# A change to a kernel

A Trainium2 kernel in raw Bass. Each change is traced through the code before it is run; then its result is given, and at the end why.

## The inputs

From the reference program:

~~~python
D_MODEL = 1024
BATCH = 1
SEQ = 512
DEPTH = 1
MEM_LEN = 256
HEAD_DIM = 64
EPS = 1e-6
A_HEADS = 6
A_PATTERNS = ((128, 1), (512, 4), (2048, 16))
N_BUCKETS = 32
REL_MAX_DIST = 2048
B_HEADS = 4
B_KEY_DIM = 64
B_VAL_DIM = 96
B_CHUNK = 64
C_HEADS = 4
N_EXPERTS = 64
TOP_K = 8
N_GROUPS = 8
TOPK_GROUPS = 4
EXPERT_HIDDEN = 256
SHARED_HIDDEN = 256
ROUTED_SCALE = 2.5
MOE_BLOCK = 128
A_WIDTH = A_HEADS * HEAD_DIM
B_QK_WIDTH = B_HEADS * B_KEY_DIM
B_WIDTH = B_HEADS * B_VAL_DIM
C_WIDTH = C_HEADS * HEAD_DIM
N_BRANCHES = 3
IN_SPLITS = (A_WIDTH, A_WIDTH, A_WIDTH, B_QK_WIDTH, B_QK_WIDTH, B_WIDTH, B_WIDTH, C_WIDTH, N_BRANCHES * D_MODEL)
IN_WIDTH = sum(IN_SPLITS)
kernel_name = 'hybrid_dilated_hgrn2_memxattn_moe_block'
_drawn_inputs = setup_inputs
def setup_inputs(seed: int = 0) -> dict:
    key = jax.random.key(seed)
    ks = jax.random.split(key, 24)
    f32 = jnp.float32
    def nrm(k, shape, scale):
        return jax.random.normal(k, shape, f32) * scale
    def gain(k, shape):
        return 1.0 + 0.02 * jax.random.normal(k, shape, f32)
    L = DEPTH
    return {
        'x': nrm(ks[0], (BATCH, SEQ, D_MODEL), 1.0),
        'mem': nrm(ks[1], (BATCH, MEM_LEN, D_MODEL), 1.0),
        'attn_norm_g': gain(ks[2], (L, D_MODEL)),
        'w_in': nrm(ks[3], (L, D_MODEL, IN_WIDTH), D_MODEL ** -0.5),
        'q_norm_a': gain(ks[4], (L, HEAD_DIM)),
        'k_norm_a': gain(ks[5], (L, HEAD_DIM)),
        'rel_bias': nrm(ks[6], (N_BUCKETS, A_HEADS), 0.1),
        'lb_logits': nrm(ks[7], (DEPTH + 1, B_QK_WIDTH), 0.5),
        'out_norm_b': gain(ks[8], (L, B_WIDTH)),
        'mem_norm_g': gain(ks[9], (L, D_MODEL)),
        'w_mem_kv': nrm(ks[10], (L, D_MODEL, 2 * C_WIDTH), D_MODEL ** -0.5),
        'q_norm_c': gain(ks[11], (L, HEAD_DIM)),
        'k_norm_c': gain(ks[12], (L, HEAD_DIM)),
        'w_branch_a': nrm(ks[13], (L, A_WIDTH, D_MODEL), A_WIDTH ** -0.5),
        'w_branch_b': nrm(ks[14], (L, B_WIDTH, D_MODEL), B_WIDTH ** -0.5),
        'w_branch_c': nrm(ks[15], (L, C_WIDTH, D_MODEL), C_WIDTH ** -0.5),
        'w_out': nrm(ks[16], (L, D_MODEL, D_MODEL), D_MODEL ** -0.5),
        'ffn_norm_g': gain(ks[17], (L, D_MODEL)),
        'w_router': nrm(ks[18], (L, D_MODEL, N_EXPERTS), D_MODEL ** -0.5),
        'router_bias': nrm(ks[19], (L, N_EXPERTS), 0.01),
        'w_exp_up': nrm(ks[20], (L, N_EXPERTS, D_MODEL, 2 * EXPERT_HIDDEN), D_MODEL ** -0.5),
        'w_exp_down': nrm(ks[21], (L, N_EXPERTS, EXPERT_HIDDEN, D_MODEL), EXPERT_HIDDEN ** -0.5),
        'w_shared_up': nrm(ks[22], (L, D_MODEL, 2 * SHARED_HIDDEN), D_MODEL ** -0.5),
        'w_shared_down': nrm(ks[23], (L, SHARED_HIDDEN, D_MODEL), SHARED_HIDDEN ** -0.5),
    }
def setup_inputs(seed=0):
    import zlib
    import numpy as np
    out = dict(_drawn_inputs(seed))
    spreads = {}
    factors = {'q_norm_a': 3.409, 'mem_norm_g': 2.954, 'q_norm_c': 3.559}
    for name, (base, spread) in spreads.items():
        noise = np.random.default_rng([zlib.crc32(name.encode()), seed]).standard_normal(out[name].shape)
        drawn = base * np.exp(spread * noise) if base else spread * noise
        out[name] = __import__('jax').numpy.asarray(drawn.astype(out[name].dtype))
    for name, factor in factors.items():
        out[name] = (out[name] * factor).astype(out[name].dtype)
    return out
~~~

## The kernel

This version passes the check below. Parts that the changes do not touch are left out, as marked.

~~~python
from contextlib import ExitStack
import numpy as np
import concourse.bass as bass
from concourse import mybir
F32 = mybir.dt.float32
F32R = mybir.dt.float32r
I32 = mybir.dt.int32
U32 = mybir.dt.uint32
ALU = mybir.AluOpType
ACT = mybir.ActivationFunctionType
AX = mybir.AxisListType
P = 128
D, T, M = 1024, 512, 256
KD, NT, NM = D // P, T // P, M // P
HD = 64
AW, BK, BV, CW = 6 * HD, 4 * HD, 4 * 96, 4 * HD
VD = 96
EPS = 1e-6
LEVELS = 7
E, FH = 64, 256
# ... lines 21 to 23 left out
SPAN = T + P
QA, KA, VA, QB, IB, OG, QC, GATES = 0, 384, 768, 1152, 1664, 2048, 2432, 2688
A_PAIRS, C_PAIRS = 3, 2
UNITS = 2 * NT
EARLY = 3 * KD - (A_PAIRS + C_PAIRS) * UNITS // 2
ROWS = 96
DMA_ENGINES = 16
# ... lines 31 to 39 stand in the diff
SETS = E // PER
TO_INT = 12582912.0
def shape_constants():
# ... lines 43 to 46 left out
    d = T - 1 - np.arange(SPAN)
# ... lines 48 to 52 left out
    last = np.where(times > 0, np.log(np.maximum(times, 1)), MASKED)
# ... lines 54 to 65 left out
def up_at(n, j, first=False):
    return j if first and n == 0 else BLOCKS * n - 1 + j
def down_at(n, last=False):
# ... lines 69 to 75 left out
def build(nc, io, out, const, u_dram, table_dram, debug=None):
    ctx = ExitStack()
    with ctx:
        def sem(name):
            return ctx.enter_context(nc.semaphore(name))
# ... lines 81 to 84 left out
        def at(offset, *shape):
            return view(arena[:, offset:offset + int(np.prod(shape))], *shape)
        def take(*shape):
            offset = top[0]
            top[0] += int(np.prod(shape))
            assert top[0] <= words, top[0]
            return offset
        square_at = take(6, P)
# ... lines 93 to 99 stand in the diff
        small = at(take(320), 320)
        x_at = take(NT, D)
        x_tok = at(x_at, NT, D)
        hT_at = take(KD, T)
        bias_at = take(6, T)
        bias = at(bias_at, 6, T)
        ring_at = take(3, KD, T)
        gates_at = take(3 * KD, T)
        gates = at(gates_at, 3 * KD, T)
        qa_at, ka_at, va_at = take(NT, AW), take(NT, AW), take(NT, AW)
# ... lines 110 to 112 left out
        ib_at, og_at = take(NT, BV), take(NT, BV)
# ... lines 114 to 118 left out
        qkT = at(qkT_at, 2, T)
        logits_at = take(2, T)
        logits, probs, probsT = at(logits_at, 2, T), at(take(2, T), 2, T), at(take(2, T), 2, T)
# ... lines 122 to 178 left out
        lo_hot = rounded("lo_hot", gates_at + 4096, NT, E, DMA_ENGINES)
        half_words = 2 * SETS * SHARE * 3 * PER
# ... lines 181 to 192 stand in the diff
        hidT = rounded("hidT", logits_at + 2048 + 768, 2, 2, 2 * ROWS)
        hid = at(qa_at, 2, FH)
        e_tanh = at(qa_at + 512, 2, FH)
        e_act = at(qa_at + 1024, 2, FH)
        most = small[:, 308:309]
        most_i = small[:, 309:310].bitcast(I32)
        rel = small[:, 312:318]
        eps = small[:, 298:299]
        ps = [ctx.enter_context(nc.psum_tensor(f"bank{n}", [P, 512], F32)) for n in range(8)]
        c_in = [sem(f"const_in{n}") for n in range(12)]
        x_in = [sem(f"x_in{t}") for t in range(NT)]
        mem_in = sem("mem_in")
        front_in = [sem(f"front_in{s}") for s in range(2)]
        front_high, front_low, front_used = map(sem, ("front_high", "front_low", "front_used"))
        f_done, f_high, f_low, gains_done, gains_out = map(sem, ("f_done", "f_high", "f_low", "gains_done", "gains_out"))
        table_out, hankel_in = sem("table_out"), sem("hankel_in")
        x_squared, x_rooted, x_normed, mem_normed = map(sem, ("x_squared", "x_rooted", "x_normed", "mem_normed"))
        unit_done, unit_out = sem("unit_done"), sem("unit_out")
        v_step = sem("v_step")
        lb_in_exp, lb_exp = sem("lb_in_exp"), sem("lb_exp")
        f_exp, f_ready, q_tanh, log_ready = map(sem, ("f_exp", "f_ready", "q_tanh", "log_ready"))
        diff_ready, expo_ready, kq_ready = map(sem, ("diff_ready", "expo_ready", "kq_ready"))
        level_done, level_taken = sem("level_done"), sem("level_taken")
        inc_done, state_ready = sem("inc_done"), sem("state_ready")
        qk_summed, qk_rooted = sem("qk_summed"), sem("qk_rooted")
        o_summed, o_rooted, og_tanh, c_summed, c_rooted = map(sem, ("o_summed", "o_rooted", "og_tanh", "c_summed", "c_rooted"))
        staged, pair_done, pair_out = map(sem, ("staged", "pair_done", "pair_out"))
        qk_done, max_ready, exp_done, pT_done, pT_out, pv_done, y_done = map(
            sem, ("qk_done", "max_ready", "exp_done", "pT_done", "pT_out", "pv_done", "y_done"))
        gate_done, gate_tanh, gate_out = map(sem, ("gate_done", "gate_tanh", "gate_out"))
        x_again, s_down_in = sem("x_again"), sem("s_down_in")
        yT_done, yT_high, yT_low, mix_done, mix_taken, mixed, mixT_high, mixT_low = map(
            sem, ("yT_done", "yT_high", "yT_low", "mix_done", "mix_taken", "mixed", "mixT_high", "mixT_low"))
        x1_done, x1_ready, x1_squared, x1_rooted, u_ready = map(sem, ("x1_done", "x1_ready", "x1_squared", "x1_rooted", "u_ready"))
        u_stored, uT_done, uT_high, uT_low, router_high, router_low = map(
            sem, ("u_stored", "uT_done", "uT_high", "uT_low", "router_high", "router_low"))
        r_done, r_tanh, r_turned, picked_ready, place_done, routed = map(sem, ("r_done", "r_tanh", "r_turned", "picked_ready", "place_done", "routed"))
        s_up, s_tanhed, s_hidden, s_hidT_done, s_hidT_out, s_down, out_ready, out_stored = map(
            sem, ("s_up", "s_tanhed", "s_hidden", "s_hidT_done", "s_hidT_out", "s_down", "out_ready", "out_stored0"))
        out_stored = [out_stored, sem("out_stored1")]
        raw_in = [sem(f"raw_in{s}") for s in range(SLOTS)]
        high_done, low_done, block_used = sem("high_done"), sem("low_done"), sem("block_used")
        place_split, hot_ready, set_done, own_ready, folded, index_ready = map(
            sem, ("place_split", "hot_ready", "set_done", "own_ready", "folded", "index_ready"))
        gather_in = [sem(f"gather_in{n}") for n in range(2)]
# ... lines 238 to 245 stand in the diff
        def block_shape(w):
            if w < G0:
# ... lines 248 to 271 left out
        def one(e):
            return slice(e, e + 1) if isinstance(e, int) else bass.ds(e, 1)
# ... lines 274 to 289 left out
        def _(sp):
# ... lines 291 to 332 left out
            with sp.Fori(0, (B0 - G0) // 2 - 1) as i:
                for q in range(2):
                    sp.wait_ge(front_low, i * 2 + (G0 + q + 1))
# ... lines 336 to 340 left out
            sp.wait_ge(max_ready, A_PAIRS * UNITS)
# ... lines 342 to 353 left out
            sp.dma_start(s_down_w[:, :, :], w_sdn).then_inc(s_down_in, 16)
            up_src = io["w_exp_up"][0].rearrange("e (p j k) n -> p e j (k n)", p=P, j=2)
# ... lines 356 to 362 stand in the diff
                elif s < 6:
# ... lines 364 to 383 stand in the diff
                    store_rows(up_at(n, j, first), u)
                if not first or n:
                    load(dn_src[:, e - 1, :], down_at(n - 1), u)
                    store_rows(down_at(n - 1), u)
# ... lines 388 to 394 stand in the diff
            load_pass(0)
            sp.wait_ge(routed, 1)
            fullest = sp.value_load(most_i[0:1, 0:1], min_val=0, max_val=T)
            with sp.If(fullest > ROWS):
                with sp.Fori(1, PASSES) as r:
                    with sp.If(fullest > r * ROWS):
                        sp.wait_ge(index_ready, r + 1)
                        load_pass(r * (BLOCKS * E))
        @block.gpsimd
        def _(pool):
# ... lines 405 to 407 left out
            for n, name in enumerate(("q_norm_a", "k_norm_a", "q_norm_c", "k_norm_c")):
                for half in range(2):
                    pool.dma_start(gain_rows[16 + n:17 + n, half * HD:(half + 1) * HD], io[name]).then_inc(c_in[1], 16)
# ... lines 411 to 417 stand in the diff
            def wait_pass(semaphore, r, scale, plus):
                if isinstance(r, int):
                    pool.wait_ge(semaphore, plus)
                else:
                    pool.reg_mul(target, turn, scale)
                    pool.reg_add(target, target, plus)
                    pool.wait_ge(index_ready, 1)
                    pool.wait_ge(semaphore, target)
            def gather(e, r):
                if e >= 2:
                    wait_pass(gT_done, r, E, e - 1)
# ... lines 429 to 443 stand in the diff
                    gather(e, r)
                for e in range(E):
                    if e + 4 < E:
                        gather(e + 4, r)
# ... lines 448 to 466 stand in the diff
                return nc.scalar.activation(o, i, ACT.Copy, **kw)
            def high_block(w):
                if w >= S0:
                    act.wait_ge(*((mixed, KD) if w == S0 else (x1_done, 2 * NT)))
                elif w >= 2:
# ... lines 472 to 474 left out
            for t in range(NT):
                act.wait_ge(x_in[t], 16)
                nc.scalar.activation(xn[:, t, :], x_tok[:, t, :], ACT.Square,
                                     accum_out=small[:, t:t + 1]).then_inc(x_squared, 1)
# ... lines 479 to 486 left out
            def feature_major(f):
                act.wait_ge(f_done, f + 1)
                dst, src = (hT[0][:, f, :], ps[4 + f % 4][:, :]) if f < KD else (memT[0][:, f - KD, :], ps[4 + f % 4][:, 0:M])
                copy(dst, src, scale=gains[:, f:f + 1]).then_inc(f_high, 1)
# ... lines 491 to 493 left out
            for k in range(2):
                act.wait_ge(unit_done, k + 1)
                copy(table[0:6, k * T:min(SPAN, (k + 1) * T)], ps[k][0:6, 0:min(T, SPAN - k * T)]).then_inc(unit_out, 1)
# ... lines 497 to 530 left out
            def take_unit(kind, k):
                n = number[kind, k]
                bank = ps[n % 4]
# ... lines 534 to 544 left out
                else:
                    dst, width = token_major[kind]
# ... lines 547 to 576 left out
            nc.scalar.activation(small[:, 236:260], small[:, 212:236], ACT.Sqrt, bias=eps,
                                 scale=1.0 / HD).then_inc(c_rooted, 1)
# ... lines 579 to 591 left out
            def attention(i, dilated, last_pair=False):
                pairs = 0 if dilated else A_PAIRS
                n0 = i * UNITS + pairs * UNITS
                act.wait_ge(pair_done, i + (pairs + 1))
                copy(qkT[:, 0, :], ps[0][:, :], scale=gains[:, (16 if dilated else 18):(17 if dilated else 19)]).then_inc(pair_out, 1)
# ... lines 597 to 603 stand in the diff
                                         accum_out=small[:, 288 + j % 2:289 + j % 2]).then_inc(exp_done, 1)
                def gate_of(k):
                    gate(k, i * 4 + (pairs * 4 + EARLY + k + 1))
                def high_gates(q):
# ... lines 608 to 621 stand in the diff
                        high_gates(0)
                    elif j == 4:
                        gate_of(2)
                    elif j == 6:
                        gate_of(3)
# ... lines 627 to 648 left out
            def root_tokens(t):
                act.wait_ge(x1_ready, NT + t + 1)
                nc.scalar.activation(u_tok[:, t, :], x_tok[:, t, :], ACT.Square,
                                     accum_out=small[:, t:t + 1]).then_inc(x1_squared, 1)
# ... lines 653 to 670 left out
            for t in range(NT):
                act.wait_ge(s_up, t + 1)
                nc.scalar.activation(s_hid[:, t, :], up_bank(t)[:, 0:FH], ACT.Tanh, scale=0.5).then_inc(s_tanhed, 1)
            def shared():
                for t in range(NT):
# ... lines 676 to 679 left out
                    if t == 0:
                        high(0, 0, 0)
                    elif t == 2:
# ... lines 683 to 689 stand in the diff
                copy(high_part[k % HIGHS], raw[k % SLOTS]).then_inc(high_done, 1)
            def high_tokens(n, m):
# ... lines 692 to 695 left out
            def gate_tanh_of(n, m, used):
                act.wait_ge(block_used, used)
                nc.scalar.activation(e_tanh[0:ROWS, n % 2, :], ps[2 + 3 * (n % 2)][0:ROWS, 0:FH], ACT.Tanh,
                                     scale=0.5).then_inc(tanh_done, 1)
# ... lines 700 to 718 stand in the diff
                if ups:
                    high_tokens(n + 2, m + 2)
                if downs:
                    high(down_at(n + 1, last), u, round0)
            def expert_pass(m0, u0, rounds, between=None, r=0):
                if between:
                    between()
                else:
                    high(0, u0, rounds)
                    high(1, u0, rounds)
                high_tokens(0, m0)
                high(2, u0, rounds)
                high(3, u0, rounds)
                gate_tanh_of(0, m0, u0 + 2)
                high_tokens(1, m0 + 1)
                high(4, u0, rounds)
                for n in range(TURN):
                    expert(n, m0 + n, u0, rounds, start=n == 0)
                with act.Fori(1, E // TURN - 1) as g:
                    for n in range(TURN):
                        expert(n, m0 + (g * TURN + n), u0 + g * (BLOCKS * TURN), rounds + g * ROUNDS)
                last = E - TURN
                for n in range(TURN):
                    expert(n, m0 + (last + n), u0 + BLOCKS * last, rounds + last // TURN * ROUNDS, last=True)
                result(TURN - 1, m0 + (E - 1), u0 + BLOCKS * E)
            expert_pass(0, 0, 0, shared)
            fullest = act.value_load(most_i[0:1, 0:1], min_val=0, max_val=T)
# ... lines 746 to 750 left out
        def _(dve):
            v = nc.vector
            steps = [0]
            def then(ins):
                steps[0] += 1
                ins.then_inc(v_step, 1)
                dve.wait_ge(v_step, steps[0])
# ... lines 758 to 881 left out
            for c in range(NT - 1):
                dve.wait_ge(inc_done, c + 1)
                for b in range(2):
                    for hh in range(2):
                        rows = slice(hh * HD, (hh + 1) * HD)
# ... lines 887 to 910 left out
            def stage(i, dilated):
                q_src, k_src = (qa, ka) if dilated else (qc, kv)
                heads = 6 if dilated else 4
                roots = [(small[:, 116:140], small[:, 140:164]), (small[:, 260:276], small[:, 276:284])][not dilated]
                for which, (src, root) in enumerate(zip((q_src, k_src), roots)):
                    tiles = NM if which and not dilated else NT
                    o_v = staging[:, which, 0:tiles, :].rearrange("p t (h e) -> p t h e", e=HD)
                    for t in range(tiles):
                        s_v = src[:, t, bass.ds(i * P, P)].rearrange("p (h e) -> p h e", e=HD)
                        r_v = root[:, bass.ds(i * 2 + t * heads, 2)]
                        v.tensor_tensor(o_v[:, t], s_v, bcast(r_v.unsqueeze(2), P, 2, HD), ALU.mult).then_inc(staged, 1)
            def gate(h, which, done):
                dve.wait_ge(gate_tanh, done)
                v.tensor_scalar(gates[:, bass.ds(which, 1), :].rearrange("p a b -> p (a b)"), ps[6 + h % 2][:, :],
                                0.5, 0.5, ALU.mult, ALU.add).then_inc(gate_out, 1)
# ... lines 926 to 936 left out
            def attention(i, dilated, base, following):
                pairs = 0 if dilated else A_PAIRS
                n0 = i * UNITS + pairs * UNITS
                q_src = qa if dilated else qc
                k = [0]
                def then(ins):
                    k[0] += 1
                    ins.then_inc(v_step, 1)
                    dve.wait_ge(v_step, base + k[0])
                def low_gates(q, half):
                    dve.wait_ge(front_high, i * 2 + (pairs * 2 + G0 + EARLY // 2 + 2 + q + 1))
                    raw_part, high_part, low_part = (a[:, KD // 2 * half:KD // 2 * (half + 1), :]
                                                     for a in (raw_block(G0 + q), *split_block(G0 + q)))
                    return v.tensor_tensor(low_part, raw_part, high_part.bitcast(F32), ALU.subtract)
                def gate_of(k):
# ... lines 952 to 991 stand in the diff
            attention(A_PAIRS - 1, True, steps[0], (0, False))
            steps[0] += a_turn
            for i in range(C_PAIRS):
                assert attention(i, False, steps[0], (i + 1, False) if i + 1 < C_PAIRS else None) == c_turn
                steps[0] += c_turn
# ... lines 997 to 1006 left out
            for m in range(KD):
# ... lines 1008 to 1014 left out
                v.tensor_tensor(gates[:, KD + m, :], gates[:, KD + m, :], gates[:, 2 * KD + m, :], ALU.add).then_inc(mixed, 1)
# ... lines 1016 to 1154 left out
            def own_parts(r):
                dve.wait_ge(set_done, r + 1)
                for g, sets in ((0, 3), (3, 3), (6, 2)):
                    bank, c0 = set_bank(g)
                    src = view(bank[:, c0:c0 + sets * 144], sets, SHARE * 3, PER)
                    dst = own_part.rearrange("p k v (g e) -> p g (k v) e", e=PER)[:, g:g + sets]
                    last = v.tensor_tensor(dst, src, bcast(own[:, None, None, :], P, sets, SHARE * 3, PER), ALU.mult)
                last.then_inc(own_ready, 1)
# ... lines 1163 to 1175 stand in the diff
            def low_tokens(n, m):
                for half in range(2):
# ... lines 1178 to 1181 left out
            def hidden(n, m, e):
                bank = ps[2 + 3 * (n % 2)]
                dve.wait_ge(tanh_done, m + 1)
# ... lines 1185 to 1192 stand in the diff
                parts = hidT[:, n % 2, :, :]
                v.tensor_tensor(parts[:, 1], ps[3][:, 0:2 * ROWS], parts[:, 0].bitcast(F32), ALU.subtract).then_inc(hidT_low, 1)
                if ups:
                    low(up_at(n + 2, 0), u)
                    low(up_at(n + 2, 1), u)
                if downs:
                    hidden(n + 1, m + 1, e + 1)
                if ups:
# ... lines 1201 to 1203 left out
            def expert_pass(m0, u0, r=0):
                if isinstance(r, int):
                    split_place(0, -1.0)
                    gate_parts()
                    dve.wait_ge(u_stored, 16 * NT)
                    dve.wait_ge(uT_done, NT)
                    for t in range(NT):
                        engine_hot(t)
                    shared_hidden(0)
                    shared_hidden(1)
                    share_hot(0)
                    shared_hidden(2)
                    shared_hidden(3)
                    share_hot(1)
                    shared()
                else:
                    dve.wait_ge(block_used, r * (BLOCKS * E))
                    split_place(r, -float(ROWS))
                    for t in range(NT):
                        engine_hot(t)
                    share_hot(0)
                    share_hot(1)
                    own_parts(r)
                    read_deal(r)
                    low(0, u0)
                    low(1, u0)
                low_tokens(0, m0)
                low(2, u0)
                low(3, u0)
                hidden(0, m0, 0)
                low_tokens(1, m0 + 1)
                low(4, u0)
                for n in range(TURN):
                    expert(n, m0 + n, n, u0)
                with dve.Fori(1, E // TURN - 1) as g:
                    for n in range(TURN):
                        expert(n, m0 + (g * TURN + n), g * TURN + n, u0 + g * (BLOCKS * TURN))
                last = E - TURN
                for n in range(TURN):
                    expert(n, m0 + (last + n), last + n, u0 + BLOCKS * last, True)
            expert_pass(0, 0)
            fullest = dve.value_load(most_i[0:1, 0:1], min_val=0, max_val=T)
# ... lines 1246 to 1250 left out
        def _(pe):
            mm = nc.tensor.matmul
            tr = nc.tensor.transpose
# ... lines 1254 to 1264 left out
            def group(g, n):
                name, _, width = groups[g]
                tiles = tiles_of.get(name, NT)
                for kh in range(2):
                    pe.wait_ge(front_low, 2 * g + kh + 1)
                    weights = split_block(2 * g + kh)
                    for t in range(tiles):
                        bank = ps[(n + t) % 4]
# ... lines 1273 to 1277 left out
                        for kk in range(4):
                            k = 4 * kh + kk
                            if g == 0:
                                left, right = [w[:, kk, t * P:(t + 1) * P] for w in weights], [part[:, k, :] for part in hT]
                            else:
                                left = [part[:, k, t * P:(t + 1) * P] for part in (memT if name == "kv" else hT)]
                                right = [w[:, kk, :] for w in weights]
# ... lines 1285 to 1292 left out
            tr(ps[3][:, 0:24], gain_rows[0:24, :], ident[0:24, 0:24]).then_inc(gains_done, 1)
# ... lines 1294 to 1300 left out
            for kind, k in plan:
# ... lines 1302 to 1313 left out
                if kind == "level":
                    left, right = (kT, qT) if k == LEVELS else (kq[k % 2], kq[k % 2])
                    if k == 0:
# ... lines 1317 to 1331 stand in the diff
                    pe.wait_ge(level_taken, 4 * (LEVELS + 1))
                    for c in range(NT - 1):
                        for b in range(2):
                            last = mm(ps[4 + c][:, b * 2 * VD:(b + 1) * 2 * VD], kdT[:, b, c * P:(c + 1) * P],
# ... lines 1336 to 1338 left out
                bank = ps[n % 4]
# ... lines 1340 to 1367 left out
            def gate_step(h, kk, which, blocks):
                if kk == 0:
                    if h % 2 == 0:
                        pe.wait_ge(front_low, blocks)
# ... lines 1372 to 1381 left out
            def attention(i, dilated, last_pair=False):
                pairs = 0 if dilated else A_PAIRS
                n0 = i * UNITS + pairs * UNITS
# ... lines 1385 to 1388 left out
                def gate_steps():
                    for _ in range(fill.pop(0)):
                        k, kk = divmod(step[0], KD)
                        gate_step(k, kk, i * 4 + (pairs * 4 + EARLY + k), i * 2 + (pairs * 2 + G0 + EARLY // 2 + k // 2 + 1))
                        step[0] += 1
                pe.wait_ge(staged, (i * (2 * NT) if dilated else i * (NT + NM)) + (A_PAIRS * 2 * NT * (not dilated) + NT + k_tiles))
                for which, tiles in ((0, NT), (1, k_tiles)):
                    for t in range(tiles):
                        last = tr(ps[which][:, t * P:(t + 1) * P], staging[:, which, t, :], ident)
# ... lines 1398 to 1423 stand in the diff
                        pe.wait_ge(y_done, n0 + (j - 1))
# ... lines 1425 to 1433 stand in the diff
                attention(i, True)
            for i in range(C_PAIRS):
                attention(i, False, i == C_PAIRS - 1)
            pe.wait_ge(y_done, (A_PAIRS + C_PAIRS) * UNITS)
            pe.wait_ge(pT_out, (A_PAIRS + C_PAIRS) * UNITS)
# ... lines 1439 to 1445 left out
            for m in range(KD):
                if m % 2 == 0:
                    pe.wait_ge(front_low, B0 + m // 2 + 1)
# ... lines 1449 to 1572 left out
            def deal_sets(r):
# ... lines 1574 to 1576 left out
                else:
                    pe.wait_ge(y_ready, r * E)
                for g in range(SETS):
                    bank, c0 = set_bank(g)
# ... lines 1581 to 1584 left out
            def deal_fold(r):
# ... lines 1586 to 1589 left out
                last.then_inc(folded, 1)
            def transpose_tokens(n, m, turn):
                pe.wait_ge(gather_in[n % 2], turn * 16 + 16)
# ... lines 1593 to 1596 left out
            def up(n, m, u, first=False):
                pe.wait_ge(gT_low, m * 2 + 2)
                for j in range(2):
                    at_place = up_at(n, j, first)
                    pe.wait_ge(low_done, u + (at_place + 1))
                    both = [high_part[at_place % HIGHS], low_part[at_place % SLOTS]]
# ... lines 1603 to 1605 left out
                                        [part[:, kk, :] for part in both], k == 0, k == KD - 1)
                    last.then_inc(block_used, 1)
# ... lines 1608 to 1615 stand in the diff
                if not last_turn or n + 2 < TURN:
                    transpose_tokens(n + 2, m + 2, turn + (n + 2) // 2)
# ... lines 1618 to 1620 left out
                if not isinstance(m, int) or m >= 1:
                    pe.wait_ge(y_ready, m)
                both = [high_part[at_place % HIGHS], low_part[at_place % SLOTS]]
# ... lines 1624 to 1628 left out
            def expert_pass(m0, u0, pair0, r=0):
                if isinstance(r, int):
                    shared()
                else:
                    deal_sets(r)
                    deal_fold(r)
                transpose_tokens(0, m0, pair0)
                up(0, m0, u0, True)
                transpose_tokens(1, m0 + 1, pair0)
                for n in range(TURN):
                    expert(n, m0 + n, u0, pair0)
                with pe.Fori(1, E // TURN - 1) as g:
                    for n in range(TURN):
                        expert(n, m0 + (g * TURN + n), u0 + g * (BLOCKS * TURN), pair0 + g * (TURN // 2))
                last = E - TURN
                for n in range(TURN):
                    expert(n, m0 + (last + n), u0 + BLOCKS * last, pair0 + last // 2, True)
            expert_pass(0, 0, 0)
            fullest = pe.value_load(most_i[0:1, 0:1], min_val=0, max_val=T)
# ... lines 1648 to 1673 left out
~~~

## The check

Each version is built for the chip and then run in the instruction-level simulator with its race detector on. The run must end, and the outputs must be finite and agree with the reference within bounds. A version can fail by a data race, a semaphore race, a deadlock, NaN or inf, wrong values, a read of memory that it has not written, or a refusal by the build. The simulator fills memory that was never written with NaN and refuses most reads of bytes that still belong to an earlier tile.

## Change 1, to the kernel above

~~~diff
--- before.py
+++ after.py
@@ -31,9 +31,9 @@
 SHARE = ROWS // DMA_ENGINES
 PASSES = -(-T // ROWS)
 DEAL = 4
-TURN = 16
+TURN = 4
 BLOCKS = 3
-SLOTS, HIGHS = 16, 4
+SLOTS, HIGHS = 12, 6
 ROUNDS = BLOCKS * TURN // SLOTS
 NO_TOKEN = 4096.0
 PER = P // DMA_ENGINES
@@ -93,7 +93,6 @@
         square = at(square_at, 6, P)
         ident, flip, counting, before, ones, level = (square[:, n, :] for n in range(6))
         index = at(take(E), E).bitcast(U32)
-        late_index, early_mark = at(take(E), E).bitcast(U32), at(take(E), E)
         slot_w = at(take(E), E)
         gains = at(take(32), 32)
         lb = at(take(8), 8)
@@ -181,12 +180,11 @@
         hi_hot = [rounded(f"hi_hot{h}", o, 2 * SETS, SHARE * 3, PER)
                   for h, o in enumerate((bias_at, staging_at + 2 * D - half_words))]
         own_part = rounded("own_part", ib_at, SHARE, 3, E)
-        slot_at = ([ring_at + 2048 * n for n in (2, 3, 4, 5, 0, 1)] + [gates_at + 2048 * n for n in (0, 1, 4, 5, 2, 3)]
-                   + [ib_at, ib_at + 2048, x_at, x_at + 2048])
+        slot_at = ([ring_at + 2048 * n for n in (2, 3, 4, 5, 0, 1)] + [gates_at + 2048 * n for n in (0, 1, 4, 5, 2, 3)])
         raw = [at(o, 4, 512) for o in slot_at]
         low_part = [rounded(f"low{n}", o, 4, 512) for n, o in enumerate(slot_at)]
         high_part = [rounded(f"high{n}", o, 4, 512) for n, o in
-                     enumerate((ka_at, ka_at + 2048, hT_at, hT_at + 2048))]
+                     enumerate((ka_at, ka_at + 2048, hT_at, hT_at + 2048, ib_at, ib_at + 2048))]
         gathered = at(staging_at, 2, D)
         y_out = at(logits_at, 2, D)
         gatheredT = rounded("gatheredT", bias_at, 2, 2, KD, ROWS)
@@ -238,8 +236,7 @@
         gT_done, gT_high, gT_low = map(sem, ("gT_done", "gT_high", "gT_low"))
         tanh_done, act_ready, hid_ready, hidT_done, hidT_high, hidT_low = map(
             sem, ("tanh_done", "act_ready", "hid_ready", "hidT_done", "hidT_high", "hidT_low"))
-        y_ready = sem("y_ready")
-        added = [sem(f"added{h}") for h in range(2)]
+        y_ready, added = map(sem, ("y_ready", "added"))
         groups = [("qf", QB, 512), ("qa", QA, AW), ("ka", KA, AW), ("va", VA, AW), ("ib", IB, BV), ("og", OG, BV),
                   ("kv", None, 2 * CW), ("qc", QC, CW)]
         G0, B0, O0, S0 = 16, 28, 32, 36
@@ -356,7 +353,7 @@
             dn_src = io["w_exp_down"][0].rearrange("e (p k) n -> p e (k n)", p=P)
             def load(src, k, u):
                 s = k % SLOTS
-                if not isinstance(u, int) or k >= SLOTS:
+                if not isinstance(u, int) or u + k >= SLOTS:
                     sp.wait_ge(block_used, u + (k - SLOTS + 1))
                 elif s < 4:
                     sp.wait_ge(x1_done, 2 * NT)
@@ -364,20 +361,14 @@
                     sp.wait_ge(front_low, S0 + s - 3)
                 elif s < 10:
                     sp.wait_ge(s_up, NT)
-                elif s < 12:
+                else:
                     sp.wait_ge(set_done, 1)
-                elif s < 14:
-                    sp.wait_ge(folded, 1)
-                else:
-                    sp.wait_ge(out_stored[s - 14], 16 * NT // 2)
                 sp.dma_start(raw[s].rearrange("p k n -> p (k n)"), src).then_inc(raw_in[s], 16)
             def store_rows(k, u):
-                if isinstance(u, int) and k in (10, 13):
-                    for t in (0, 1) if k == 10 else (2, 3):
+                if isinstance(u, int) and u + k in (10, 11):
+                    for t in (0, 1) if u + k == 10 else (2, 3):
                         sp.wait_ge(out_ready, t + 1)
                         sp.dma_start(out[0, t * P:(t + 1) * P, :], x_tok[:, t, :]).then_inc(out_stored[t // 2], 16)
-                    if k == 10:
-                        sp.wait_ge(gather_in[0], 16)
             def load_turn(e, n, u, first=False):
                 for j in range(2):
                     load(up_src[:, e, j, :], up_at(n, j, first), u)
@@ -388,7 +379,9 @@
             def load_pass(u0):
                 for n in range(TURN):
                     load_turn(n, n, u0, True)
-                with sp.Fori(1, E // TURN) as g:
+                for n in range(TURN):
+                    load_turn(TURN + n, n, u0 + BLOCKS * TURN)
+                with sp.Fori(2, E // TURN) as g:
                     for n in range(TURN):
                         load_turn(g * TURN + n, n, u0 + g * (BLOCKS * TURN))
                 load(dn_src[:, E - 1, :], BLOCKS * TURN - 1, u0 + BLOCKS * (E - TURN))
@@ -411,7 +404,7 @@
             pool.dma_start(rel[0:32, :], io["rel_bias"]).then_inc(c_in[5], 16)
             pool.dma_start(bucket[0:33, :], const["bucket"]).then_inc(c_in[6], 16)
             pool.dma_start(out_norm, bcast(io["out_norm_b"], P, BV)).then_inc(c_in[7], 16)
-            bound, low_bound = pool.to_reg(T - 1), pool.to_reg(T // 2 - 1)
+            bound = pool.to_reg(T - 1)
             out_rows = out.rearrange("a t d -> (a t) d")
             turn = pool.alloc_register("passes_done")
             target = pool.alloc_register("wait_value")
@@ -429,15 +422,13 @@
                 pool.indirect_dma_start(gathered[0:ROWS, e % 2, :], None, u_dram,
                                         bass.IndirectOffsetOnAxis(ap=index[0:ROWS, e:e + 1], axis=0),
                                         bounds_check=bound, oob_is_err=False).then_inc(gather_in[e % 2], 16)
-            def scatter(e, h, r):
-                if h == 0:
-                    wait_pass(y_ready, r, E, e + 1)
+            def scatter(e, r):
+                wait_pass(y_ready, r, E, e + 1)
                 if not isinstance(r, int) or e >= 1:
-                    wait_pass(added[h], r, 16 * E, 16 * e)
-                rows = late_index if h else index
-                pool.indirect_dma_start(out_rows, bass.IndirectOffsetOnAxis(ap=rows[0:ROWS, e:e + 1], axis=0),
-                                        y_out[0:ROWS, e % 2, :], None, bounds_check=bound if h else low_bound,
-                                        oob_is_err=False, compute_op=ALU.add).then_inc(added[h], 16)
+                    wait_pass(added, r, 16 * E, 16 * e)
+                pool.indirect_dma_start(out_rows, bass.IndirectOffsetOnAxis(ap=index[0:ROWS, e:e + 1], axis=0),
+                                        y_out[0:ROWS, e % 2, :], None, bounds_check=bound, oob_is_err=False,
+                                        compute_op=ALU.add).then_inc(added, 16)
             def expert_pass(r):
                 wait_pass(index_ready, r, 1, 1)
                 for e in range(4):
@@ -448,19 +439,20 @@
                     if isinstance(r, int) and e == 0:
                         for h in range(2):
                             pool.wait_ge(out_stored[h], 16 * NT // 2)
-                    for h in range(2):
-                        scatter(e, h, r)
-                for h in range(2):
-                    wait_pass(added[h], r, 16 * E, 16 * E)
+                    scatter(e, r)
             pool.wait_ge(u_stored, 16 * NT)
-            expert_pass(0)
+            pool.wait_ge(routed, 1)
             pool.reg_mov(turn, 0)
             fullest = pool.value_load(most_i[0:1, 0:1], min_val=0, max_val=T)
             with pool.If(fullest > ROWS):
+                expert_pass(0)
                 with pool.Fori(1, PASSES) as r:
                     with pool.If(fullest > r * ROWS):
                         pool.reg_add(turn, turn, 1)
                         expert_pass(r)
+                        wait_pass(added, r, 16 * E, 16 * E)
+            with pool.If(fullest < ROWS + 1):
+                expert_pass(0)
         @block.scalar
         def _(act):
             def copy(o, i, **kw):
@@ -597,7 +589,7 @@
                 width = T if dilated else M
                 copy(qkT[:, 1, 0:width], ps[1][:, 0:width], scale=gains[:, (17 if dilated else 19):(18 if dilated else 20)]).then_inc(pair_out, 1)
                 def exponential(j):
-                    keys = (j % NT + 1) * P if dilated else M
+                    keys = (j // 2 + 1) * P if dilated else M
                     act.wait_ge(max_ready, n0 + (j + 1))
                     src = logits[:, j % 2, 0:keys] if dilated else ps[2 + j % 2][:, 0:keys]
                     nc.scalar.activation(probs[:, j % 2, 0:keys], src, ACT.Exp, bias=small[:, 284 + j % 2:285 + j % 2],
@@ -608,14 +600,14 @@
                     act.wait_ge(front_in[q], i * 16 + 16 * (pairs + (G0 + EARLY // 2 + 2) // 2 + 1))
                     copy(split_block(G0 + q)[0], raw_block(G0 + q)).then_inc(front_high, 1)
                 exponential(0)
+                exponential(1)
                 for j in range(UNITS):
-                    keys = (j % NT + 1) * P if dilated else M
-                    if j == 0:
-                        exponential(1)
+                    keys = (j // 2 + 1) * P if dilated else M
                     act.wait_ge(pT_done, n0 + (j + 1))
                     copy(probsT[:, j % 2, 0:keys], ps[4][:, 0:keys]).then_inc(pT_out, 1)
-                    if 0 < j < UNITS - 1:
+                    if j % 2 and j < UNITS - 1:
                         exponential(j + 1)
+                        exponential(j + 2)
                     if j == 1:
                         gate_of(1)
                     elif j == 2:
@@ -683,7 +675,10 @@
                         high(1, 0, 0)
             def high(k, u, round0):
                 if isinstance(u, int) and u + k < HIGHS:
-                    act.wait_ge(s_up, NT)
+                    if k < 4:
+                        act.wait_ge(s_up, NT)
+                    else:
+                        act.wait_ge(folded, 1)
                 else:
                     act.wait_ge(block_used, u + (k - HIGHS + 1))
                 act.wait_ge(raw_in[k % SLOTS], round0 * 16 + 16 * (k // SLOTS + 1))
@@ -700,19 +695,17 @@
             def result(n, m, used):
                 act.wait_ge(block_used, used)
                 if not isinstance(m, int) or m >= 2:
-                    for h in range(2):
-                        act.wait_ge(added[h], m * 16 - 16)
+                    act.wait_ge(added, m * 16 - 16)
                 copy(y_out[0:ROWS, n % 2, 0:512], ps[4][0:ROWS, :])
                 copy(y_out[0:ROWS, n % 2, 512:1024], ps[6][0:ROWS, :]).then_inc(y_ready, 1)
             def expert(n, m, u, round0, start=False, last=False):
                 ups, downs = not last or n + 2 < TURN, not last or n + 1 < TURN
                 act.wait_ge(hidT_done, m + 1)
                 copy(hidT[:, n % 2, 0, :], ps[3][:, 0:2 * ROWS]).then_inc(hidT_high, 1)
-                if ups:
-                    high(up_at(n + 2, 0), u, round0)
                 if not start:
                     result(n + 1, m - 1, u + (down_at(n - 1) + 1))
                 if ups:
+                    high(up_at(n + 2, 0), u, round0)
                     high(up_at(n + 2, 1), u, round0)
                 if downs:
                     gate_tanh_of(n + 1, m + 1, u + (up_at(n + 1, 1) + 1))
@@ -952,40 +945,46 @@
                     which = i * 4 + (pairs * 4 + EARLY + k)
                     gate(k, which, which + 1)
                 def maximum(j):
-                    keys = (j % NT + 1) * P if dilated else M
+                    keys = (j // 2 + 1) * P if dilated else M
                     dve.wait_ge(qk_done, n0 + (j + 1))
                     src = ps[2 + j % 2][:, 0:keys]
                     if dilated:
-                        start = (NT - 1 - j % NT) * P
-                        table_h = bias[:, bass.ds(i * 2 + j // NT, 1), start:T].rearrange("p a b -> p (a b)")
+                        start = (NT - 1 - j // 2) * P
+                        table_h = bias[:, bass.ds(i * 2 + j % 2, 1), start:T].rearrange("p a b -> p (a b)")
                         then(v.tensor_tensor(logits[:, j % 2, 0:keys], src, table_h, ALU.add))
                         src = logits[:, j % 2, 0:keys]
                     v.tensor_reduce(small[:, 284 + j % 2:285 + j % 2], src, AX.X, ALU.max, negate=True).then_inc(max_ready, 1)
                 maximum(0)
+                maximum(1)
                 for j in range(UNITS):
-                    if j + 1 < UNITS:
+                    hh, t = j % 2, j // 2
+                    if hh == 0:
+                        dve.wait_ge(exp_done, n0 + (j + 2))
+                        then(v.reciprocal(small[:, 292 + 2 * (t % 2):294 + 2 * (t % 2)], small[:, 288:290]))
+                    elif j + 2 < UNITS:
                         maximum(j + 1)
-                    if j in (2, 4, 7):
-                        gate_of((j + 1) // 2 - (j > 4))
-                    if j == 3:
-                        low_gates(0, 0)
-                    elif j == 5:
-                        low_gates(0, 1).then_inc(front_low, 1)
+                        maximum(j + 2)
                     if j == 1 and following:
                         dve.wait_ge(pair_done, i + (pairs + 1))
                         stage(*following)
-                    dve.wait_ge(exp_done, n0 + (j + 1))
-                    then(v.reciprocal(small[:, 292 + j % 2:293 + j % 2], small[:, 288 + j % 2:289 + j % 2]))
+                    elif j == 2:
+                        gate_of(1)
+                    elif j == 3:
+                        low_gates(0, 0)
+                    elif j == 5:
+                        gate_of(2)
+                        low_gates(0, 1).then_inc(front_low, 1)
+                    elif j == 7:
+                        gate_of(3)
                     dve.wait_ge(pv_done, n0 + (j + 1))
-                    dst = q_src[:, j % NT, bass.ds(i * P + (j // NT) * HD, HD)]
-                    v.tensor_scalar(dst, ps[j % 2][:, 0:HD], small[:, 292 + j % 2:293 + j % 2], None,
+                    v.tensor_scalar(q_src[:, t, bass.ds(i * P + hh * HD, HD)], ps[hh][:, 0:HD], small[:, 292 + 2 * (t % 2) + hh:293 + 2 * (t % 2) + hh], None,
                                     ALU.mult).then_inc(y_done, 1)
                 if following:
                     gate_of(4)
                 low_gates(1, 0)
                 low_gates(1, 1).then_inc(front_low, 1)
                 return k[0]
-            a_turn, c_turn = 2 * UNITS, UNITS
+            a_turn, c_turn = UNITS + UNITS // 2, UNITS // 2
             with dve.Fori(0, A_PAIRS - 1) as i:
                 assert attention(i, True, i * a_turn + steps[0], (i + 1, True)) == a_turn
             steps[0] += (A_PAIRS - 1) * a_turn
@@ -1163,13 +1162,9 @@
             def read_deal(r):
                 dve.wait_ge(folded, r + 1)
                 if not isinstance(r, int):
-                    for h in range(2):
-                        dve.wait_ge(added[h], r * (16 * E))
+                    dve.wait_ge(added, r * (16 * E))
                 v.tensor_reduce(slot_w[0:ROWS, :], ps[7][0:ROWS, E:3 * E].rearrange("p (v e) -> p e v", v=2), AX.X, ALU.add)
-                v.tensor_scalar(index[0:ROWS, :], ps[7][0:ROWS, 0:E], NO_TOKEN, None, ALU.add)
-                then(v.tensor_scalar(early_mark[0:ROWS, :], ps[7][0:ROWS, 0:E], T // 2 - NO_TOKEN, 2.0 * NO_TOKEN, ALU.is_lt, ALU.mult))
-                v.scalar_tensor_tensor(late_index[0:ROWS, :], ps[7][0:ROWS, 0:E], NO_TOKEN, early_mark[0:ROWS, :],
-                                       ALU.add, ALU.add).then_inc(index_ready, 1)
+                v.tensor_scalar(index[0:ROWS, :], ps[7][0:ROWS, 0:E], NO_TOKEN, None, ALU.add).then_inc(index_ready, 1)
             def low(k, u):
                 dve.wait_ge(high_done, u + (k + 1))
                 v.tensor_tensor(low_part[k % SLOTS], raw[k % SLOTS], high_part[k % HIGHS].bitcast(F32), ALU.subtract).then_inc(low_done, 1)
@@ -1185,8 +1180,10 @@
                 v.scalar_tensor_tensor(e_act[0:ROWS, n % 2, :], e_tanh[0:ROWS, n % 2, :], 1.0, bank[0:ROWS, 0:FH], ALU.add,
                                        ALU.mult).then_inc(act_ready, 1)
                 dve.wait_ge(act_ready, m + 1)
-                v.scalar_tensor_tensor(hid[0:ROWS, n % 2, :], e_act[0:ROWS, n % 2, :], slot_w[0:ROWS, one(e)],
-                                       bank[0:ROWS, FH:2 * FH], ALU.mult, ALU.mult).then_inc(hid_ready, 1)
+                v.scalar_tensor_tensor(hid[0:ROWS, n % 2, :].rearrange("p (k f) -> p f k", k=2),
+                                       e_act[0:ROWS, n % 2, :].rearrange("p (f k) -> p f k", k=2), slot_w[0:ROWS, one(e)],
+                                       bank[0:ROWS, FH:2 * FH].rearrange("p (f k) -> p f k", k=2), ALU.mult,
+                                       ALU.mult).then_inc(hid_ready, 1)
             def expert(n, m, e, u, last=False):
                 ups, downs = not last or n + 2 < TURN, not last or n + 1 < TURN
                 dve.wait_ge(hidT_high, m + 1)
@@ -1317,15 +1314,17 @@
                         pe.wait_ge(f_low, 2 * KD)
                     if k < LEVELS:
                         pe.wait_ge(kq_ready, k + 1)
-                    for q in range(4):
+                    for q in (0, 2):
                         if k > 0:
-                            pe.wait_ge(level_taken, 4 * (k - 1) + q + 1)
-                        rows = slice(q % 2 * HD, (q % 2 + 1) * HD)
+                            pe.wait_ge(level_taken, 4 * (k - 1) + q + 2)
                         for z in range(4):
                             b, c = z % 2, q // 2 * 2 + z // 2
-                            last = mm(ps[4 + q][:, z * P:(z + 1) * P], left[rows, b, c * P:(c + 1) * P],
-                                      right[rows, b, c * P:(c + 1) * P], start=True, stop=True)
-                        last.then_inc(level_done, 1)
+                            for hh in range(2):
+                                rows = slice(hh * HD, (hh + 1) * HD)
+                                last = mm(ps[4 + q + hh][:, z * P:(z + 1) * P], left[rows, b, c * P:(c + 1) * P],
+                                          right[rows, b, c * P:(c + 1) * P], start=True, stop=True)
+                                if z == 3:
+                                    last.then_inc(level_done, 1)
                     continue
                 if kind == "increments":
                     pe.wait_ge(unit_out, number["kdT", 1] + 1)
@@ -1398,26 +1397,27 @@
                 last.then_inc(pair_done, 1)
                 gate_steps()
                 def scores_of(j):
-                    hh, t = divmod(j, NT)
+                    t = j // 2
                     keys = (t + 1) * P if dilated else M
-                    rows = slice(hh * HD, (hh + 1) * HD)
                     if j >= 2:
-                        pe.wait_ge(max_ready if dilated else exp_done, n0 + (j - 1))
-                    mm(ps[2 + j % 2][:, 0:keys], qkT[rows, 0, t * P:(t + 1) * P], qkT[rows, 1, 0:keys], start=True,
-                       stop=True).then_inc(qk_done, 1)
+                        pe.wait_ge(exp_done, n0 + j)
+                    for c0 in range(0, keys, 2 * P):
+                        c1 = min(c0 + 2 * P, keys)
+                        for hh in range(2):
+                            rows = slice(hh * HD, (hh + 1) * HD)
+                            last = mm(ps[2 + hh][:, c0:c1], qkT[rows, 0, t * P:(t + 1) * P], qkT[rows, 1, c0:c1], start=True, stop=True)
+                            if c1 == keys:
+                                last.then_inc(qk_done, 1)
                 pe.wait_ge(pair_out, i * 2 + (2 * pairs + 2))
                 scores_of(0)
-                scores_of(1)
                 gate_steps()
                 for j in range(UNITS):
-                    hh, t = divmod(j, NT)
+                    hh, t = j % 2, j // 2
                     tiles = t + 1 if dilated else NM
                     pe.wait_ge(exp_done, n0 + (j + 1))
                     for kt in range(tiles):
-                        last = tr(ps[4][:, kt * P:(kt + 1) * P], probs[:, j % 2, kt * P:(kt + 1) * P], ident)
+                        last = tr(ps[4][:, kt * P:(kt + 1) * P], probs[:, hh, kt * P:(kt + 1) * P], ident)
                     last.then_inc(pT_done, 1)
-                    if j + 2 < UNITS:
-                        scores_of(j + 2)
                     gate_steps()
                     pe.wait_ge(pT_out, n0 + (j + 1))
                     if j >= 2:
@@ -1425,9 +1425,11 @@
                     for kt in range(tiles):
                         values = (va[:, kt, bass.ds(i * P + hh * HD, HD)] if dilated
                                   else kv[:, kt, bass.ds(i * P + (CW + hh * HD), HD)])
-                        last = mm(ps[j % 2][:, 0:HD], probsT[:, j % 2, kt * P:(kt + 1) * P], values,
+                        last = mm(ps[hh][:, 0:HD], probsT[:, hh, kt * P:(kt + 1) * P], values,
                                   start=kt == 0, stop=kt == tiles - 1)
                     last.then_inc(pv_done, 1)
+                    if hh == 0 and j + 2 < UNITS:
+                        scores_of(j + 2)
                 gate_steps()
                 pe.wait_ge(y_done, n0 + UNITS)
             with pe.Fori(0, A_PAIRS) as i:
@@ -1608,8 +1610,7 @@
             def expert(n, m, u, turn, last_turn=False):
                 pe.wait_ge(hid_ready, m + 1)
                 for f in range(2):
-                    last = tr(ps[3][:, f * ROWS:(f + 1) * ROWS], hid[0:ROWS, n % 2, :].rearrange("p (f k) -> p k f", k=2)[:, f, :],
-                              ident[0:ROWS, 0:ROWS])
+                    last = tr(ps[3][:, f * ROWS:(f + 1) * ROWS], hid[0:ROWS, n % 2, f * P:(f + 1) * P], ident[0:ROWS, 0:ROWS])
                 last.then_inc(hidT_done, 1)
                 if not last_turn or n + 1 < TURN:
                     up(n + 1, m + 1, u)
~~~

### Trace

**Step 1. Hunks in order.**
- Constants: `TURN` 16→4, `SLOTS` 16→12, `HIGHS` 4→6, so `ROUNDS` = 3·4//12 = 1.
- Arena: `late_index`, `early_mark` go (128 words freed). `slot_at` loses its ib and x entries, and `high_part` gains ib_at and ib_at+2048.
- `added` becomes one semaphore.
- SP: load guard on `u + k`, stores at blocks 10 and 11, the wait on `gather_in[0]` gone, second turn unrolled.
- Pool: one scatter per expert, `routed` wait, `expert_pass(0)` in two branches.
- ACT: attention order, `high` guard, `result` before the first `high`.
- DVE: attention order, paired reciprocals, `read_deal`, permuted `hid`.
- PE: level products, scores and units by head pairs, contiguous `hid` transposes.

**Step 2. Does the load ring still line up?** Printed: `up_at(n, j)` = 3n−1+j, with 0, 1 for the first. `down_at` is partly left out; the expected sequence is up0 = 0,1; up1 = 2,3; down0 = 4; up2 = 5,6; down1 = 7; up3 = 8,9; down2 = 10. The unrolled second turn has u = 12 and k = −1, so u+k = 11 and s = −1 % 12 = 11, which takes `set_done`. Next k = 0 gives u+k = 12 and waits `block_used` ≥ 12+0−11 = 1, the use of slot 0. Middle, g = 2: u = 24, k = −1 waits 12, block 11's use. Last: k = 11, u = 180 waits 180, meaning block 179, same slot. The old test `k >= SLOTS` would have misjudged u = 12; the new one does not.

**Step 3. Are early slots free?** Slots 10 and 11 are gates+4096 and gates+6144, exactly the 4·64·16 = 4096 words of `lo_hot`. `set_done` covers its readers. In pass r SP waits `index_ready` r+1 first, which follows `folded` r+1.

**Step 4. High buffers 4 and 5 over `own_part`.** `own_part` is 6·3·64 = 1152 words at ib_at. In pass 0, `high(4)` and `high(5)` wait `act.wait_ge(folded, 1)`, the end of the fold that reads it. Could pass r's `high(4)` land on a live `own_part`? It waits for `raw_in[4]` of that pass, whose load follows `index_ready` r+1. In the other direction, DVE writes `own_part` after `block_used` r·192. Both directions are held. The words after ib were previously raw slots 12 and 13 under the same `folded` condition.

**Step 5. Counts for raw and high.** `raw_in` target is round0·16 + 16·(k//12+1). For u = 12, k = 15, round0 = 1 this is 48, the third load of slot 3 (blocks 3, 15, 27); 12+15 = 27 agrees. Since 12 % 6 = 0, `k % HIGHS` is stable across turns. `high(6)` waits `block_used` 1, freeing buffer 0.

**Step 6. Does moving `result` ahead of `high` make a cycle?** ACT expert 1 copies hidT, then waits `block_used` 5 (down0). PE needs high/low 4 and `hidT_low` 1 for that, all issued in the start and expert 0. Then `high(8)` waits 3, `high(9)` waits 4, and tanh(2) waits 7, needing blocks 5 and 6, split in expert 0. DVE expert 1's `low(8)` waits for ACT past `result`, which needs only earlier DVE work. No cycle.

**Step 7. SP stores.** After load 10 SP waits `out_ready` 2, after load 11 `out_ready` 4. DVE gives these in `shared()` before its expert loop, needing no block beyond those loaded. x_at is no longer a slot, so removing slot waits on `out_stored` exposes nothing. Pool still waits both `out_stored` before scatter 0.

**Step 8. Scatters.** Scatter e waits `added` ≥ 16e, so only one accumulating DMA is in flight. The Trainium skill's page "DMA: Bandwidth & Descriptors" warns that accumulates on the same bytes lose additions unless the earlier semaphore is awaited; that wait is present. `y_out[m%2]` is rewritten after `added` ≥ 16m−16, completion of scatter m−2. Empty slots carry 4096 > 511 and are skipped. Index rewriting in pass r waits `added` r·1024.

**Step 9. Does any engine await the last scatter?** With fullest ≤ 96, `expert_pass(0)` ends after issuing scatter 63, and the old final wait is gone. Nothing later in printed code reads `out`. The closing lines 1648 to 1673 are left out, so completion before the end is open. With fullest > 96, pass r waits `added` for r·1024+1024. The two conditions, > 96 and < 97, are complementary, so pass 0 runs once. `routed` precedes the value load, as on SP.

**Step 10. Is `read_deal` safe without `then`?** `slot_w` is written one instruction before `index`, whose completion raises `index_ready`. `hidden` reads `slot_w` only after `tanh_done`, behind gather and matmul. The skill page on TensorE calls DVE's queue strict FIFO, and the chain starts at a later DVE instruction's completion.

**Step 11. `hid` layout.** Position k·128+f receives element 2f+k, scalar aside. Transposing columns f·P gives partition p element 2p+f, matching `"e (p k) n"`. Inputs are SBUF plus one PSUM operand, output SBUF with step 128: legal.

**Step 12. Attention by hand.** PE `scores_of(0)` gives `qk_done` 1, 2. DVE does maxima 0, 1; ACT exp 0, 1. DVE j=0 waits `exp_done` 2, then one reciprocal over 288:290. PE j=0 transposes, pv(0), then `scores_of(2)` waits `exp_done` 2, so banks 2 and 3 are free. DVE j=1 does maxima 2, 3. ACT exp 2, 3 come after the j=1 copy. Is 288 overwritten before the reciprocal reads it? exp(2) waits `max_ready` 3, issued after the waited reciprocal. Probs 0 and 1 are both transposed by `pT_done` 2. pv(2) waits `y_done` 1 for bank 0. Middle j=3 and last j=5 give exp 4 to 7; j=6 issues no scores. DVE steps: 8+4 = 12 = `UNITS + UNITS // 2`, and 4 in the memory branch.

**Step 13. Row tiles and banks.** Head 0 writes bank 2 only, head 1 bank 3 only; the level products keep 4+q and 5+q apart similarly. The skill page "PSUM — Partial Sum Buffer" makes two row tiles of one tiling mode that write one bank × quadrant at the same time a collision; no such pair overlaps here. The second score chunk's `start=True` clears bits, not data. Level waits: q=0 needs 4(k−1)+2, q=2 needs 4(k−1)+4, covering both banks.

**Step 14. Gate fills.** The `fill` list is left out; there are still 11 `gate_steps` calls. DVE's gate 2 moves from j=4 to j=5. Its tanh comes at ACT j=4, and exp 4, 5 are ready by then, so PE can reach its j=5 fill. The next user of that bank is the same pair's gate 4, after DVE's gate 2 has raised `gate_out`. `low_gates(0, ...)` feeds this pair's gate 4 as well, and its place, j=3 and j=5, is unchanged, ahead of DVE's `pv_done` wait at j=5.

**Step 15. Weighing.** No certain fault was found. The riskiest new access is ACT's write of `high_part[4]` over `own_part`, closed by `act.wait_ge(folded, 1)`. The residual doubts are the unawaited last scatter and the unseen fill list. A pass is forecast.

Verdict before the run: it passes the check (chance of passing: 82 in 100).

### Result

The version passed the check.

## Why change 1 passed

A near version deadlocked:

~~~text
DeadlockException: Deadlock detected!
simulate(): machine quiescent with 30 timeline(s) still parked — deadlock:
  core 0 I-1831: parked on SemWait { wait: SyncWait { sync_type: semaphore, id: 204, ant_name: Some("out_stored1"), wait_mode: sem_ge_imm, wait_value: Some(32), wait_reg: None }, receive_overhead_ns: 8 }
  core 0 I-2757: parked on SemWait { wait: SyncWait { sync_type: semaphore, id: 238, ant_name: Some("added"), wait_mode: sem_ge_imm, wait_value: Some(16), wait_reg: None }, receive_overhead_ns: 8 }
[cut]
~~~

From that version to this one:

~~~diff
--- before.py
+++ after.py
@@ -354,5 +354,5 @@
             def load(src, k, u):
                 s = k % SLOTS
-                if not isinstance(u, int) or k >= SLOTS:
+                if not isinstance(u, int) or u + k >= SLOTS:
                     sp.wait_ge(block_used, u + (k - SLOTS + 1))
                 elif s < 4:
@@ -366,6 +366,6 @@
                 sp.dma_start(raw[s].rearrange("p k n -> p (k n)"), src).then_inc(raw_in[s], 16)
             def store_rows(k, u):
-                if isinstance(u, int) and k in (10, 11):
-                    for t in (0, 1) if k == 10 else (2, 3):
+                if isinstance(u, int) and u + k in (10, 11):
+                    for t in (0, 1) if u + k == 10 else (2, 3):
                         sp.wait_ge(out_ready, t + 1)
                         sp.dma_start(out[0, t * P:(t + 1) * P, :], x_tok[:, t, :]).then_inc(out_stored[t // 2], 16)
@@ -380,5 +380,7 @@
                 for n in range(TURN):
                     load_turn(n, n, u0, True)
-                with sp.Fori(1, E // TURN) as g:
+                for n in range(TURN):
+                    load_turn(TURN + n, n, u0 + BLOCKS * TURN)
+                with sp.Fori(2, E // TURN) as g:
                     for n in range(TURN):
                         load_turn(g * TURN + n, n, u0 + g * (BLOCKS * TURN))
~~~

With `TURN = 4` the integer-addressed first turn of the load stream ends at block 10, so the store of tiles 2 and 3, tied to block 11, could easily never be issued. The new lines keep it: `load_turn(TURN + n, n, u0 + BLOCKS * TURN)` runs the second turn with u = 12 as an integer. Its first upload has k = -1, so `u + k in (10, 11)` holds at 11 and `out_stored[1]` receives 2·16 = 32.

The near version tested `k in (10, 11)` and entered `Fori` at once. Its first turn reaches only k = 0 to 10. Inside `Fori`, u is no integer, and the final load of k = 11 has no `store_rows`. The message shows I-1831 parked on `out_stored1` ≥ 32, likely Pool's wait before scatter 0. I-2757, parked on `added` ≥ 16, is likely `result` at m = 2, since 2·16 - 16 = 16. The rule is from the code: a wait needs an issued increment.

The guard `u + k >= SLOTS` closes another gap. For the final load (u = 180, k = 11) the old test is false, leaving only `set_done`. The new one waits `block_used` 180, the use of block 179 in slot 11. That unguarded reload is not run in isolation; the cut message shows only the deadlock.

The trace in hindsight. The forecast was right. Step 7 decided it, resting on step 2: block 11 is reached with integer u, so both stores are issued. Neither step says that the store would vanish without the unrolled turn. 

Step 2 did find the guard's point for u = 12, and its count of 180 for the last load holds. The pass settles, for the simulator, step 9's unawaited last scatter and step 14's unseen `fill` list; neither is settled for a chip. Step 2 took `down_at` from an expected sequence, step 3's readers of `lo_hot` and step 14's fill rest on left-out lines. The removed `sp.wait_ge(gather_in[0], 16)` was listed in step 1 but never traced.

To carry over. When a turn length shrinks, list the block numbers reached while the base is still a Python integer, and check that every one-time store or guard keyed to a block number still fires, using base plus offset.
